# A change to a kernel

A Trainium2 kernel in raw Bass. Each change is traced through the code before it is run; then its result is given, and at the end why.

## The inputs

From the reference program:

~~~python
D_MODEL = 2048
BATCH = 1
SEQ = 256
DEPTH = 1
CHUNK = 64
EPS = 1e-6
MIX_WIDTH = D_MODEL
SSD_HEAD_DIM = 64
SSD_INNER = MIX_WIDTH // 2
SSD_HEADS = SSD_INNER // SSD_HEAD_DIM
SSD_GROUPS = 2
SSD_STATE = 128
SSD_CONV = 4
SSD_CONV_DIM = SSD_INNER + 2 * SSD_GROUPS * SSD_STATE
FOX_HEAD_DIM = 64
FOX_INNER = MIX_WIDTH - SSD_INNER
FOX_HEADS = FOX_INNER // FOX_HEAD_DIM
Q_BLOCK = 128
PEER_HEADS = 8
PEER_N_KEYS = 128
PEER_N_EXPERTS = PEER_N_KEYS * PEER_N_KEYS
PEER_KEY_DIM = 256
PEER_TOPK = 16
PEER_TOKEN_BLOCK = 128
IN_SPLITS = (SSD_INNER, SSD_CONV_DIM, SSD_HEADS, FOX_INNER, FOX_INNER, FOX_INNER, FOX_HEADS)
IN_PROJ_DIM = sum(IN_SPLITS)
N_MEM = 256
HEAD_DIM = 128
N_ATTN_HEADS = 8
ATTN_WIDTH = N_ATTN_HEADS * HEAD_DIM
CONV_CH = D_MODEL // 2
MIX_WIDTH_2 = ATTN_WIDTH + CONV_CH
IN_WIDTH = 3 * ATTN_WIDTH + 2 * CONV_CH
CONV_K = 31
MOBA_BLOCK = 256
MOBA_TOPK = 3
Q_CHUNK = 64
N_BUCKETS = 32
MAX_DISTANCE = 2048
N_CROSS_HEADS = 4
CROSS_HEAD_DIM = 128
def setup_inputs(seed=0):
    out = dict(first_inputs(seed))
    for name, value in second_inputs(seed + 1).items():
        if name != "x":
            out[name + "_2"] = value
    return out
def setup_inputs(seed=0):
    import zlib
    import numpy as np
    out = dict(_drawn_inputs(seed))
    spreads = {}
    factors = {'g_mix_2': 5.426,
     'conv_b_2': 3.152,
     'conv_ln_g_2': 5.822,
     'conv_ln_b_2': 6.466,
     'g_cross_2': 8.0,
     'g_mem_2': 8.0,
     'g_mlp_2': 9.465,
     'g_final_2': 7.911}
    for name, (base, spread) in spreads.items():
        noise = np.random.default_rng([zlib.crc32(name.encode()), seed]).standard_normal(out[name].shape)
        drawn = base * np.exp(spread * noise) if base else spread * noise
        out[name] = __import__('jax').numpy.asarray(drawn.astype(out[name].dtype))
    for name, factor in factors.items():
        out[name] = (out[name] * factor).astype(out[name].dtype)
    return out
~~~

## The kernel

This version passes the check below. Parts that the changes do not touch are left out, as marked.

~~~python
import numpy as np
import concourse.bass as bass
from concourse import mybir
from concourse.alu_op_type import AluOpType as ALU
from contextlib import ExitStack
F32 = mybir.dt.float32
F32R = mybir.dt.float32r
U32 = mybir.dt.uint32
ACT = mybir.ActivationFunctionType
AX = mybir.AxisListType
P = 128
D = 2048
# ... lines 13 to 15 left out
UNIT = 2048
EPS = 1e-6
RAW = 4
SPLIT = 2
# ... lines 20 to 33 left out
STREAM += [("u0", "F", 16), ("u1", "F", 16), ("e0", "F", 16), ("e1", "F", 16)]
# ... lines 35 to 42 left out
UNIT0, ROUND0 = {}, {}
_u = _g = 0
for _name, _kind, _n in STREAM:
    UNIT0[_name], ROUND0[_name] = _u, _g
# ... lines 47 to 66 left out
        self.eng, self.sem, self.n, self.loops = eng, sem, 0, []
# ... lines 68 to 72 left out
    def do(self, inst):
        self.did(inst)
        self.wait()
# ... lines 76 to 89 left out
def build(nc, x_in, mem_in, stream, cols_in, consts_in, rows_in, wide_in, wdtf_in, keys_in,
          rel_in, onehot_in, u_rows, v_rows, out):
    ctx = ExitStack()
    with ctx:
# ... lines 94 to 103 left out
        def sem(name):
            return ctx.enter_context(nc.semaphore(name))
        raw = sb("raw", [P, RAW, UNIT])
        w_hi = [sb(f"w_hi{i}", [P, UNIT], F32R) for i in range(SPLIT)]
        w_lo = [sb(f"w_lo{i}", [P, UNIT], F32R) for i in range(SPLIT)]
# ... lines 109 to 167 left out
        cand = at("cand", [P, 2, TT, 256], F32, work_at + 24576)
        onehot = at("onehot", [P, PICKS, TOPK], F32, work_at + 24576)
        pick_a = at("pick_a", [P, 8, P], F32, work_at + 24576)
        pick_b = at("pick_b", [P, 8, P], F32, work_at + 28672)
        gbuf = at("gbuf", [P, 4, TBLOCKS, 4 * TBLOCK], F32, work_at + 16384)
        pk = work_at + 32768
        top_v = [at(f"top_v{tt}", [P, 16, TOPK], F32, o) for tt, o in enumerate((pk, wdtf_at))]
        top_i = [at(f"top_i{tt}", [P, 16, TOPK], U32, o + 1024) for tt, o in enumerate((pk, wdtf_at))]
        top_f = at("top_f", [P, 16, TOPK], F32, pk + 2048)
        sc = at("sc", [P, TT, PEER_HEADS, TOPK], F32, pk + 3072)
        pos = [at(f"pos{tt}", [P, PEER_HEADS, TOPK], U32, pk + o) for tt, o in enumerate((4096, 12928))]
        posab = at("posab", [P, 2, PICKS], U32, pk + 4608)
        posf = at("posf", [P, 2, PICKS], F32, pk + 5632)
        picked = at("picked", [P, TT, 3, PICKS], F32, pk + 6656)
        pickT = at("pickT", [P, 3, T], F32, pk + 9728)
        gsum = at("gsum", [P, TT, PEER_HEADS], F32, pk + 12800)
        first = at("first", [P, PEER_HEADS], F32, pk + 12864)
        qT = at("qT", [P, 16, T], F32, a2_at)
        keys = at("keys", [P, 16, P], F32, a2_at + 16384)
        s_sb = [at("s_sb0", [P, 16, P], F32, a2_at + 24576), at("s_sb1", [P, 16, P], F32, work_at + 16384)]
        stage = at("stage", [P, 2, PEER_KEYS, TBLOCK], F32, a2_at + 16384)
        e0_both = at("e0_both", [P, 2, 8192], F32R, a2_at + 16384)
        act1 = at("act1", [P, KT, T], F32, a2_at)
        E1_SPAN, E1_HI = 24064, 20480
        e1_both = at("e1_both", [P, E1_SPAN], F32R, a2_at)
        brev = at("brev", [P, ATTN_HEADS, T], F32, a1_at)
        gate = at("gate", [P, 2, T], F32, a1_at + 8192)
        relT = at("relT", [ATTN_HEADS, REL + 1], F32, a1_at + 10240)
        oneh_sb = at("oneh_sb", [BUCKETS, REL], F32, a1_at + 12288)
        rel_sb = at("rel_sb", [BUCKETS, ATTN_HEADS], F32, a1_at + 14336)
        q2 = at("q2", [P, ATTN_HEADS, T], F32, a1_at + 16384)
        val = at("val", [P, CONV_TILES, T], F32, a1_at + 24576)
        conv = at("conv", [P, CONV_TILES, T], F32, work_at)
        k2 = at("k2", [P, ATTN_HEADS, T], F32, work_at + 8192)
        v2 = at("v2", [P, TT, 1024], F32, work_at + 8192)
        ln_buf = at("ln_buf", [P, 2, T], F32, wdtf_at)
        accT = at("accT", [P, KT, T], F32, x_at)
        got = at("got", [P, 2, D], F32, work_at)
        wide2 = at("wide2", [P, D], F32, work_at + 8192)
        h_rows = at("h_rows", [P, D], F32, pk)
        acc_rows = at("acc_rows", [P, D], F32, pk)
        xm = at("xm", [P, TT, D], F32, work_at + 16384)
        mem = at("mem", [P, TT, D], F32, work_at)
        wide_l = at("wide_l", [P, D], F32, pk)
        ckT = at("ckT", [P, 4, T], F32, work_at + 40960)
        cv = at("cv", [P, TT, 512], F32, work_at + 34816)
        junk_part = at("junk_part", [P, 512], F32, work_at + 45056)
        cqT = at("cqT", [P, 4, T], F32, work_at + 24576)
        norm = at("norm", [P, TT, D], F32, work_at)
        bank = [psum(f"bank{i}") for i in range(8)]
        raw_full = [sem(f"raw_full{i}") for i in range(RAW)]
        hi_done = sem("hi_done")
        split_done = sem("split_done")
        mm_done = sem("mm_done")
        mm_part = sem("mm_part")
        bank_free = sem("bank_free")
        dve_own = sem("dve_own")
# ... lines 225 to 230 stand in the diff
        lmean_done = sem("lmean_done")
        norm_dve = sem("norm_dve")
        norm_act = sem("norm_act")
        fsq_done = sem("fsq_done")
        fmean_done = sem("fmean_done")
        fin_act = sem("fin_act")
        y_final = sem("y_final")
        s_rel = sem("s_rel")
        sq_done = sem("sq_done")
        rs_done = sem("rs_done")
        normed = sem("normed")
        tr_done = sem("tr_done")
        tmp_full = sem("tmp_full")
        tmp_split = sem("tmp_split")
        a2_ready = sem("a2_ready")
        wd_done = sem("wd_done")
        s_sp = sem("s_sp")
        dtf_done = sem("dtf_done")
        sp_dve = sem("sp_dve")
        sp_act = sem("sp_act")
        s_cum = sem("s_cum")
        cum_dve = sem("cum_dve")
        pad_done = sem("pad_done")
        s_row = [sem(f"s_row{i}") for i in range(4)]
        conv_done = sem("conv_done")
        xbc_done = sem("xbc_done")
        cb_done = sem("cb_done")
        cbm_done = sem("cbm_done")
        xs_done = sem("xs_done")
        xdt_done = sem("xdt_done")
        arow_done = sem("arow_done")
        seg_done = sem("seg_done")
        exp_done = sem("exp_done")
        m_done = sem("m_done")
        y_done = sem("y_done")
        y_out = sem("y_out")
        ysq_done = sem("ysq_done")
        ms_done = sem("ms_done")
        rv_done = sem("rv_done")
        rt_done = sem("rt_done")
        at_s = sem("at_s")
        at_max = sem("at_max")
        at_exp = sem("at_exp")
        at_p = sem("at_p")
        at_t = sem("at_t")
        at_tc = sem("at_tc")
        at_o = sem("at_o")
        at_oc = sem("at_oc")
        resid = sem("resid")
        s_wide = sem("s_wide")
        s_keys = sem("s_keys")
        sk_done = sem("sk_done")
        sk_copied = sem("sk_copied")
        sm_dve = sem("sm_dve")
        sm_act = sem("sm_act")
        picks_done = sem("picks_done")
        pickT_psum = sem("pickT_psum")
# ... lines 288 to 293 left out
        g_full = [sem(f"g_full{i}") for i in range(4)]
        s_xd = sem("s_xd")
        idx_done = sem("idx_done")
        s_idx = sem("s_idx")
        s_rows = sem("s_rows")
        rows_done = sem("rows_done")
        s_got = [sem(f"s_got{i}") for i in range(2)]
        got_used = sem("got_used")
        row_act = sem("row_act")
        s_xm = sem("s_xm")
        sel_done = sem("sel_done")
        sel_added = sem("sel_added")
        acc_turned = sem("acc_turned")
        acc_merged = sem("acc_merged")
        xsq_done = sem("xsq_done")
        y_ready = sem("y_ready")
        ysq2_done = sem("ysq2_done")
        mean_done = sem("mean_done")
        root_done = sem("root_done")
        pow_set = sem("pow_set")
        g_used = sem("g_used")
        s_relT = sem("s_relT")
        relT_done = sem("relT_done")
        s_relw = sem("s_relw")
        s_brev = sem("s_brev")
        e1_ready = sem("e1_ready")
        pair_copied = sem("pair_copied")
        pair_sum = sem("pair_sum")
        gated = sem("gated")
        cv_done = sem("cv_done")
        mu_done = sem("mu_done")
        cen_done = sem("cen_done")
        csq_done = sem("csq_done")
        var_done = sem("var_done")
        cn_done = sem("cn_done")
        cn_silu = sem("cn_silu")
        cn_hi = sem("cn_hi")
        seg_raw = sem("seg_raw")
        s_mem = sem("s_mem")
        s_out = sem("s_out")
        fin = sem("fin")
        gates_d = nc.dram_tensor("gates_scratch", (TBLOCKS, P, PEER_KEYS * TBLOCK), F32, kind="Internal").ap()
        x_d = nc.dram_tensor("x_scratch", (T, D), F32, kind="Internal").ap()
        rel_d = nc.dram_tensor("rel_scratch", (ATTN_HEADS, 512), F32, kind="Internal").ap()
        NORMS = ["ln1", "ln2", "gmem", "gcross", "gmlp", "final"]
        NQ = {n: i for i, n in enumerate(NORMS)}
        SQ = {n: i for i, n in enumerate(n for n in NORMS if n not in ("ln2", "final"))}
        OUT1_FREE, DOWN_FREE = 4 * ROUND0["out1"] + 4, 4 * ROUND0[f"down{FF_ROUNDS - 1}"] + 4
        BUILDS = ["ln1", "ln2"] + [f"u{r}" for r in range(2, PEER_ROUNDS)] + ["gmem", "gmix", "gcross", "gmlp"]
        BUILDS += [f"up{r}" for r in range(FF_ROUNDS)]
        BQ = {n: 16 * i for i, n in enumerate(BUILDS)}
        TRQ = {n: 16 * i for i, n in enumerate(n for n in BUILDS if n[0] != "u")}
        RING = {n: 2 if n == "gmem" else 4 for n in NORMS + ["gmix"]}
        BUILT = {n: a2 if n in ("gmix", "gcross") else a1 for n in NORMS + ["gmix"]}
        RU, RB, RT = 32, 24, 16
        EB = 32
        GROUPS = TD // 4
# ... lines 351 to 356 stand in the diff
            return e0_both[:, half, k * T:k * T + TD]
        def e1_tile(half, k):
            at0 = k * T if half else E1_HI + k * TD
            return e1_both[:, at0:at0 + TD]
        def e1_pair(k):
            hi = e1_tile(0, k)
            return bass.AP(tensor=hi.tensor, offset=hi.offset,
                           ap=[[E1_SPAN, P], [k * T - E1_HI - k * TD, 2], [1, TD]])
        PART = 3 * UNIT // 4
        JOBS_U, JOBS_E = (1, 4, 7, 10, 13), tuple(range(0, 16, 2))
        JOB_AT, _n = {}, 0
        for _r in range(2, PEER_ROUNDS - 1):
            for _kind, _ks in (("u", JOBS_U), ("e", JOBS_E)):
                for _k in _ks:
                    if _n < 2 * GJ:
                        JOB_AT[_kind, _r, _k] = _n
                        _n += 1
        assert _n == 2 * GJ
        ROW_ACT_AT = next(at for at, n in JOB_AT.items() if n == GJ)
        HEAD0 = {"fox": 0, "moba": FOX_HEADS, "cross": FOX_HEADS + ATTN_HEADS}
        CAUSAL = dict(segs=[(0, P), (P, 2 * P)], turns=[(0, 0), (P, P), (2 * P, 2 * P)],
                      pv=[(0, 0, 2 * P, 0), (1, 2 * P, P, P)], width=3 * P)
        FULL = dict(segs=[(0, 2 * P), (2 * P, 2 * P)], turns=[(0, 0), (2 * P, P), (P, 2 * P), (3 * P, 3 * P)],
                    pv=[(0, 0, 2 * P, 0), (1, 2 * P, 2 * P, 0)], width=4 * P)
        FOX = dict(CAUSAL, name="fox", heads=FOX_HEADS, d=64, masked=True, p=fox_p, slots=4, t=fox_t, t_slots=2,
                   s_banks=[4], o_banks=[7, 5], heads_out=2, dst=a2, kt=Z_TILES)
        MOBA = dict(CAUSAL, name="moba", heads=ATTN_HEADS, d=P, masked=True, p=moba_p, slots=3, t=moba_t, t_slots=8,
                    s_banks=[4], o_banks=[7, 4], heads_out=1, dst=a1, kt=0)
        CROSS = dict(FULL, name="cross", heads=CROSS_HEADS, d=P, masked=False, p=cross_p, slots=2, t=cross_t, t_slots=2,
                     s_banks=[4, 5], o_banks=[7], heads_out=1, dst=a2, kt=0)
        OUT0 = {"fox": 0, "moba": FOX_HEADS // 2, "cross": FOX_HEADS // 2 + ATTN_HEADS}
        MIX_STEPS = 38
        MIX_ORDER = [8, 9, 10, 11, 0, 1, 2, 3, 4, 5, 6, 7]
        SSD_AT = 8
        FOX_AT = 19
        MIX2_STEPS = 48
        HEAD2_AT = 18
        OUT2_AT = {37: (0, 1), 38: (2, 3), 41: (4, 5, 6, 7)}
        KEYS_AT = {2 * h + 3: h for h in range(PEER_HEADS)}
        WQ_STEPS = 18
        CROSS_STEPS = CROSS_HEADS + 4
        TAP_ORDER = [(i, d) for p in range(0, CONV_TILES, 2) for d in range(CONV_K) for i in (p, p + 1)]
        TAPS = [0] * 4 + [8] * 14 + [6] * 16 + [8] * 5 + [0] * 9
        assert len(TAPS) == MIX2_STEPS and sum(TAPS) == CONV_TILES * CONV_K
        TAPS_TO = [sum(TAPS[:s]) for s in range(MIX2_STEPS + 1)]
        CONV_END = [next(s for s in range(MIX2_STEPS) if TAPS_TO[s + 1] > TAP_ORDER.index((i, CONV_K - 1)))
                    for i in range(CONV_TILES)]
        LN_AT = CONV_END[-1] + 1
        block = ctx.enter_context(nc.Block())
        @block.sync
        def _(sp_eng):
            eng = nc.sync
            for tt in range(TT):
                eng.dma_start(x[:, tt, :], x_in[tt * P:(tt + 1) * P, :]).then_inc(s_x[tt], 16)
            for j in range(RAW):
                eng.dma_start(raw[:, j, :], stream[j, :, :]).then_inc(raw_full[j], 16)
            with eng.Fori(1, UNITS // RAW) as g:
                for j in range(RAW):
                    eng.wait_ge(split_done, g * RAW + (j - RAW + 1))
                    eng.dma_start(raw[:, j, :], stream[bass.ds(g * RAW + j, 1), :, :].rearrange("a p n -> p (a n)"))\
                        .then_inc(raw_full[j], 16)
            for half in range(2):
                hs = slice(half * 1024, half * 1024 + 1024)
                eng.wait_ge(fin, half + 1)
                eng.dma_start(out[0:P, hs], x[:, 0, hs]).then_inc(s_out, 16)
                eng.wait_ge(fin_act, half + 1)
                eng.dma_start(out[P:T, hs], x[:, 1, hs]).then_inc(s_out, 16)
            eng.wait_ge(s_out, 64)
        @block.gpsimd
        def _(pool):
            eng = nc.gpsimd
            own = Steps(eng, pool_own)
            eng.dma_start(cols[:, :], cols_in).then_inc(s_small, 16)
            eng.dma_start(consts[:, :], consts_in).then_inc(s_small, 16)
            eng.dma_start(wdtf[:, :, :], wdtf_in).then_inc(s_dtf, 16)
            eng.dma_start(rows[:, :], rows_in.partition_broadcast(P)).then_inc(s_dtf, 16)
            own.do(eng.memset(stat[:, 12:14], -0.5))
            eng.memset(half_pow[:, :], -0.5).then_inc(pow_set, 1)
            def rsqrt(name):
                eng.wait_ge(sq_done, TT * (SQ[name] + 1))
                own.do(eng.tensor_scalar(stat[:, 4:6], stat[:, 0:2], 1.0 / D, EPS, ALU.mult, ALU.add))
                root = eng.tensor_tensor(stat[:, 2:4], stat[:, 4:6], stat[:, 12:14], ALU.pow)
                if name == "gcross":
                    own.do(root)
                    root = eng.tensor_scalar(stat[:, 14:16], stat[:, 2:4], -1.0, None, ALU.mult)
                if name == "gmlp":
                    own.do(root)
                    root = eng.tensor_tensor(stat[:, 14:16], stat[:, 2:4], stat[:, 2:4], ALU.mult)
                root.then_inc(rs_done, 1)
            for tt in range(TT):
                eng.wait_ge(sq_done, tt + 1)
                own.do(eng.tensor_scalar(stat[:, 4 + tt:5 + tt], stat[:, tt:tt + 1], 1.0 / D, EPS, ALU.mult, ALU.add))
                eng.tensor_tensor(stat[:, 2 + tt:3 + tt], stat[:, 4 + tt:5 + tt], stat[:, 12 + tt:13 + tt], ALU.pow).then_inc(rs_first, 1)
            eng.wait_ge(rs_first, TT)
            eng.sem_inc(rs_done, 1)
            eng.wait_ge(s_sp, 2)
            for half, p0 in ((0, 64), (1, 0)):
                for c in (half, 2 + half):
                    own.do(eng.memset(qk_pad[p0:p0 + 64, :, c, :], 0.0))
                eng.memset(qk_pad[p0:p0 + 1, :, half, :], 1.0).then_inc(pad_done, 1)
            eng.wait_ge(cum_dve, 1)
            for h in range(FOX_HEADS):
                t, half = h // 2, h % 2
                if t >= 4:
                    eng.wait_ge(at_s, 2 * (t - 4) + 2)
                eng.dma_start(qk_pad[64 - 64 * half:65 - 64 * half, t % 4, 2 + half, :], cumT[h:h + 1, :])\
                    .then_inc(s_row[t % 4], 16)
            eng.wait_ge(lmean_done, 1)
            eng.tensor_tensor(stat[:, 2:4], stat[:, 4:6], stat[:, 12:14], ALU.pow).then_inc(rs_done, 1)
            eng.wait_ge(mm_done, UNIT0["wq"])
            eng.dma_start(keys[:, :, :], keys_in).then_inc(s_keys, 16)
            eng.wait_ge(resid, 2)
            eng.dma_start(x_d.rearrange("(t p) d -> p t d", p=P), x[:, :, :]).then_inc(s_xd, 16)
            eng.wait_ge(s_xd, 16)
            eng.wait_ge(idx_done, 1)
            for c in range(GROUPS_G):
                ps, js = slice(c * G, c * G + G), slice(c * GJ, c * GJ + GJ)
# ... lines 474 to 479 stand in the diff
            def gather(n):
                src = u_rows if n < GJ else v_rows
                eng.indirect_dma_start(got[:, n % 2, :], None, src,
                                       bass.IndirectOffsetOnAxis(ap=row_idx[:, n % GJ:n % GJ + 1], axis=0))\
                    .then_inc(s_got[n % 2], 16)
            for i in range(2):
                eng.wait_ge(g_write[i], 16 * (TBLOCKS // 2))
            load_gates(0, 2)
            load_gates(0, 3)
            for r in range(1, 3):
                for g in range(4):
                    eng.wait_ge(g_used, 16 * (r - 1) + 4 * (g + 1))
                    load_gates(r, g)
            eng.wait_ge(s_idx, 16 * 3 * GROUPS_G)
            eng.wait_ge(mm_done, UNIT0["e1"])
            gather(0)
            eng.dma_start(wide2[:, :], wide_in[2:3, :].partition_broadcast(P)).then_inc(s_rows, 16)
            eng.wait_ge(mm_done, UNIT0["u2"])
            for c in range(GROUPS_G):
                eng.dma_start(h_rows[c * G:c * G + G, :], x_d[0:G, :]).then_inc(s_rows, 16)
            eng.wait_ge(rows_done, 1)
            gather(1)
            for r in range(2, PEER_ROUNDS):
                for kind in "ue":
                    for k in range(16):
                        if kind == "u" and k % 4 == 3 and r < PEER_ROUNDS - 1:
                            eng.wait_ge(g_used, 16 * r + k + 1)
                            load_gates(r + 1, k // 4)
                        n = JOB_AT.get((kind, r, k))
                        if n is not None and n + 2 < 2 * GJ:
                            eng.wait_ge(got_used, n + 1)
                            gather(n + 2)
            eng.wait_ge(got_used, 2 * GJ)
            eng.dma_start(mem[:, :, :], mem_in.rearrange("(t p) d -> p t d", p=P)).then_inc(s_mem, 16)
            rsqrt("gmem")
            eng.dma_start(wide_l[:, :], wide_in[0:1, :].partition_broadcast(P)).then_inc(s_wide, 16)
            eng.wait_ge(g_used, 16 * PEER_ROUNDS)
            eng.dma_start(xm[:, :, :], x_d.rearrange("(t p) d -> p t d", p=P)).then_inc(s_xm, 16)
            eng.wait_ge(pow_set, 1)
            eng.wait_ge(mean_done, 1)
            eng.tensor_tensor(root4[:, :], mean4[:, :], half_pow[:, :], ALU.pow).then_inc(root_done, 1)
            eng.wait_ge(mm_done, UNIT0["vg"] + 1)
            eng.dma_start(rel_sb[:, :], rel_in).then_inc(s_rel, 16)
            eng.dma_start(oneh_sb[:, :], onehot_in).then_inc(s_rel, 16)
            eng.wait_ge(relT_done, 1)
            eng.dma_start(rel_d[:, 0:REL], relT[:, 0:REL]).then_inc(s_relw, 16)
            eng.wait_ge(s_relw, 16)
            hankel = bass.AP(tensor=rel_d.tensor, offset=0, ap=[[1, P], [512, ATTN_HEADS], [1, T]])
            eng.dma_start(brev[:, :, :], hankel).then_inc(s_brev, 16)
            rsqrt("gcross")
            rsqrt("gmlp")
            eng.wait_ge(mm_done, UNIT0["up0"] + 1)
            eng.dma_start(wide[:, :], wide_in[1:2, :].partition_broadcast(P)).then_inc(s_wide, 16)
            eng.wait_ge(fmean_done, 1)
            eng.tensor_tensor(stat[:, 2:4], stat[:, 4:6], stat[:, 12:14], ALU.pow).then_inc(rs_done, 1)
        @block.scalar
        def _(act):
            eng = nc.scalar
            def hi(landed, k):
                eng.wait_ge(raw_full[k % RAW], landed)
                eng.activation(w_hi[k % SPLIT][:, :], raw[:, k % RAW, :], ACT.Copy).then_inc(hi_done, 1)
            def ahead(u, *loops):
                k = u + 2
                eng.wait_ge(mm_done, lin(u + 1, *loops))
                hi(lin(16 * (k // RAW + 1), *((v, n * 16 // RAW) for v, n in loops)), k)
            def ahead_first(u):
                k = u + 2
                eng.wait_ge(mm_part, u - UNIT0["e0"] + 1)
                eng.wait_ge(raw_full[k % RAW], 16 * (k // RAW + 1))
                eng.activation(w_hi[k % SPLIT][:, 0:PART], raw[:, k % RAW, 0:PART], ACT.Copy)
            def ahead_rest(u):
                k = u + 2
                eng.wait_ge(mm_done, u + 1)
                eng.activation(w_hi[k % SPLIT][:, PART:UNIT], raw[:, k % RAW, PART:UNIT], ACT.Copy).then_inc(hi_done, 1)
# ... lines 554 to 598 left out
            def head_exp(a, i):
                h = HEAD0[a["name"]] + i
                eng.wait_ge(at_max, h + 1)
                for q, (c, n) in enumerate(a["segs"]):
# ... lines 603 to 619 left out
            eng.sem_inc(bank_free, 4)
# ... lines 621 to 627 left out
            for j in range(SPLIT):
# ... lines 629 to 743 left out
            for k in range(16):
                u, groups = UNIT0["u1"] + k, GATES_UNIT.get(k, [])
# ... lines 746 to 906 left out
        def _(dve):
            eng = nc.vector
            own = Steps(eng, dve_own)
            def lo(done, k):
                eng.wait_ge(hi_done, done)
                eng.tensor_tensor(w_lo[k % SPLIT][:, :], raw[:, k % RAW, :], w_hi[k % SPLIT][:, :].bitcast(F32),
                                  ALU.subtract).then_inc(split_done, 1)
            def ahead(u, *loops):
                lo(lin(u + 3, *loops), u + 2)
            def split(dst, kt, src, sig, ap=None):
# ... lines 917 to 919 left out
                eng.tensor_tensor(l, src, h.bitcast(F32), ALU.subtract).then_inc(sig, 1)
            def scaled_lo(name, kt):
                dst = BUILT[name]
                eng.wait_ge(tmp_full, BQ[name] + kt + 1)
                eng.scalar_tensor_tensor(dst[1][:, kt, :], bank[4 + kt % RING[name]][:, 0:T], col(name, kt),
                                         dst[0][:, kt, :].bitcast(F32), ALU.mult, ALU.subtract).then_inc(tmp_split, 1)
# ... lines 926 to 983 left out
            def head_max(a, i):
# ... lines 985 to 989 left out
                for q, (c, n) in enumerate(a["segs"]):
# ... lines 991 to 1003 left out
            def head_norm(a, i):
# ... lines 1005 to 1007 left out
                for q, (c, n) in enumerate(a["segs"]):
# ... lines 1009 to 1019 left out
            eng.tensor_tensor(wd[1][:, :, :], wdtf[:, :, :], wd[0][:, :, :].bitcast(F32), ALU.subtract).then_inc(wd_done, 1)
            for j in range(SPLIT):
# ... lines 1022 to 1085 left out
            def segments(h):
# ... lines 1087 to 1090 left out
                for k, (dst, src, bias) in enumerate([(0, 0, 0), (P, P, 2), (T, P, 1)]):
# ... lines 1092 to 1094 left out
                eng.sem_inc(seg_done, 1)
# ... lines 1096 to 1204 left out
                        continue
                    if one is not None and k == 0:
                        eng.wait_ge(sk_copied, TT * (one + 1))
                    if two is not None and k == 0:
                        sums(two)
                    best8(k, (key_rows(one) if one is not None else []) + (pair_rows(two) if two is not None else []))
                if s < 16:
                    ahead(UNIT0["wq"] + s)
                else:
                    fill()
            for tt in range(TT):
                own.did(eng.tensor_copy(top_f[:, :, :], top_i[tt][:, :, :]))
                tf = top_f[:, :, :].rearrange("p (h two) k -> p h two k", two=2)
                own.did(eng.tensor_copy(first[:, :], sc[:, tt, :, 0]))
                pf = pos[tt][:, :, :].rearrange("p h k -> p (h k)")
                own.did(eng.tensor_scalar(posab[:, 0, :], pf, 4, None, ALU.logical_shift_right))
                own.did(eng.tensor_scalar(posab[:, 1, :], pf, 15, None, ALU.bitwise_and))
                own.wait()
                eng.tensor_tensor(sc[:, tt, :, :], sc[:, tt, :, :],
                                  first[:, :].unsqueeze(2).to_broadcast([P, PEER_HEADS, TOPK]),
                                  ALU.subtract).then_inc(sm_dve, 1)
                own.do(eng.tensor_copy(posf[:, :, :], posab[:, :, :]))
                for half in range(2):
                    if waiting:
                        fill()
                    own.do(eng.tensor_tensor(onehot[:, :, :], C("iota", 0, TOPK).unsqueeze(1).to_broadcast([P, PICKS, TOPK]),
                                             posf[:, half, :].unsqueeze(2).to_broadcast([P, PICKS, TOPK]), ALU.is_equal))
                    oh = onehot[:, :, :].rearrange("p (h k) a -> p h k a", h=PEER_HEADS)
                    own.do(eng.tensor_tensor(oh, oh, tf[:, :, half, :].unsqueeze(2).to_broadcast([P, PEER_HEADS, TOPK, TOPK]),
                                             ALU.mult))
                    if waiting:
                        fill()
                    own.do(eng.tensor_reduce(picked[:, tt, half, :], onehot[:, :, :], AX.X, ALU.add))
            while waiting:
                fill()
            for tt in range(TT):
                eng.wait_ge(sm_act, tt + 1)
                own.do(eng.tensor_reduce(gsum[:, tt, :], sc[:, tt, :, :], AX.X, ALU.add))
                own.do(eng.reciprocal(gsum[:, tt, :], gsum[:, tt, :]))
                eng.tensor_tensor(picked[:, tt, 2, :].rearrange("p (h k) -> p h k", h=PEER_HEADS), sc[:, tt, :, :],
                                  gsum[:, tt, :].unsqueeze(2).to_broadcast([P, PEER_HEADS, TOPK]), ALU.mult)\
                    .then_inc(picks_done, 1)
            own.do(eng.scalar_tensor_tensor(pick_f[:, :], picked[0:G, 0, 0, :], float(PEER_KEYS), picked[0:G, 0, 1, :],
                                            ALU.mult, ALU.add))
            eng.tensor_copy(pick_idx[:, :], pick_f[:, :]).then_inc(idx_done, 1)
            eng.wait_ge(pickT_psum, 1)
            own.did(eng.tensor_copy(pickT[:, 0:2, :].rearrange("p a t -> p (a t)"), bank[6][:, :]))
            own.did(eng.tensor_copy(pickT[:, 2, :], bank[7][:, 0:T]))
            own.wait()
            def picks(q):
                if q >= 2:
                    eng.wait_ge(g_mm, 4 * (q - 1))
                j = 4 * (q % 2)
                eng.tensor_tensor(pick_b[:, j:j + 4, :], C("iota").unsqueeze(1).to_broadcast([P, 4, P]),
                                  pickT[:, 1, G + 4 * q:G + 4 * q + 4].unsqueeze(2).to_broadcast([P, 4, P]),
                                  ALU.is_equal).then_inc(ohb_done, 1)
                for i in range(4):
# ... lines 1262 to 1271 stand in the diff
            def blocks(ap):
                return ap.rearrange("p (b t) -> p b t", t=TBLOCK)
            def weigh(tile, g, j):
                eng.tensor_tensor(blocks(tile), blocks(tile), gates_of(g, j), ALU.mult).then_inc(g_used, 1)
            def gated0(g):
                if g >= 2:
                    eng.wait_ge(g_full[g], 16)
                for j in range(4):
                    weigh(act0[:, 4 * g + j, 0:TD], g, j)
                if g % 2 == 0:
                    eng.wait_ge(g_write[g // 2], 16 * (TBLOCKS // 2))
                for n in range(4 * g, 4 * g + 4):
                    eng.wait_ge(g_used, n + 1)
                    own.did(eng.tensor_copy(e0_tile(0, n), act0[:, n, 0:TD]))
                own.wait()
                for n in range(4 * g, 4 * g + 4):
                    eng.tensor_tensor(e0_tile(1, n), act0[:, n, 0:TD], e0_tile(0, n).bitcast(F32), ALU.subtract)\
                        .then_inc(a2_ready, 1)
            def gated1(k):
                if k == 0:
                    eng.wait_ge(s_idx, 16 * 3 * GROUPS_G)
                if k % 4 == 0:
                    eng.wait_ge(g_full[k // 4], 16 * (1 + (k >= 8)))
                weigh(act1[:, k, 0:TD], k // 4, k % 4)
                eng.wait_ge(g_used, 16 + k + 1)
                own.do(eng.tensor_copy(e1_tile(0, k), act1[:, k, 0:TD]))
                eng.tensor_tensor(e1_tile(1, k), act1[:, k, 0:TD], e1_tile(0, k).bitcast(F32), ALU.subtract)\
                    .then_inc(e1_ready, 1)
            def accumulate(r, k):
                eng.wait_ge(mm_done, UNIT0[f"e{r}"] + k + 1)
                acc = accT[:, k, G:T]
                if r == 0:
                    if k == 0:
                        eng.wait_ge(s_xd, 16)
                    own.do(eng.tensor_copy(acc, bank[k % 4][:, 0:TD]))
                else:
                    own.do(eng.tensor_tensor(acc, bank[k % 4][:, 0:TD], acc, ALU.add))
                eng.tensor_tensor(acc, bank[k % 4][:, TD:2 * TD], acc, ALU.add).then_inc(bank_free, 1)
            def pair_add(r, k):
                n, j = 16 * (r - 2) + k + 1, k % 4
                eng.wait_ge(pair_copied, n)
                eng.tensor_tensor(tmp[:, j, 0:TD], tmp[:, j, 0:TD], bank[j][:, 0:TD], ALU.add).then_inc(pair_sum, 1)
                eng.wait_ge(pair_sum, n)
                eng.sem_inc(bank_free, 1)
            def gating(r, k):
                g, j = k // 4, k % 4
                t = tmp[:, j, 0:TD]
                if j == 0:
                    eng.wait_ge(g_full[g], 16 * (r + (g >= 2)))
                eng.wait_ge(tmp_full, BQ[f"u{r}"] + k + 1)
                weigh(t, g, j)
                eng.wait_ge(g_used, 16 * r + k + 1)
                own.do(eng.tensor_copy(a2[0][:, k, 0:TD], t))
                eng.tensor_tensor(a2[1][:, k, 0:TD], t, a2[0][:, k, 0:TD].bitcast(F32), ALU.subtract).then_inc(tmp_split, 1)
            def job(n):
                rows_got = got[:, n % 2, :]
                if n == GJ:
                    eng.wait_ge(row_act, 1)
                    own.do(eng.tensor_tensor(row_gate[:, :], row_gate[:, :], row_dot[:, :], ALU.mult))
                eng.wait_ge(s_got[n % 2], 16 * (n // 2 + 1))
                if n < GJ:
                    inst = eng.tensor_tensor_reduce(rows_got, rows_got, h_rows[:, :], 1.0, 0.0, ALU.mult, ALU.add, row_dot[:, n:n + 1])
                elif n == GJ:
                    inst = eng.tensor_scalar(acc_rows[:, :], rows_got, row_gate[:, 0:1], None, ALU.mult)
                else:
                    eng.wait_ge(got_used, n)
                    inst = eng.scalar_tensor_tensor(acc_rows[:, :], rows_got, row_gate[:, n - GJ:n - GJ + 1], acc_rows[:, :],
                                                    ALU.mult, ALU.add)
                inst.then_inc(got_used, 1)
            def sel_add():
                eng.wait_ge(sel_done, 1)
                eng.tensor_copy(accT[:, :, 0:G], bank[4][:, :].rearrange("p (k g) -> p k g", g=G)).then_inc(sel_added, 1)
            def merge(c):
                for tt in range(TT):
                    eng.wait_ge(acc_turned, 2 * c + tt + 1)
                    xs = xm[:, tt, c * 512:c * 512 + 512]
                    eng.tensor_tensor(xs, bank[6 + tt][:, :], xs, ALU.add).then_inc(acc_merged, 1)
            def widen(c):
                if c == 0:
                    eng.wait_ge(s_wide, 16)
                for tt in range(TT):
                    eng.wait_ge(xsq_done, 2 * c + tt + 1)
                    xs = xm[:, tt, c * 512:c * 512 + 512]
                    eng.tensor_tensor(xs, xs, wide_l[:, c * 512:c * 512 + 512], ALU.mult).then_inc(y_ready, 1)
            def means():
                eng.wait_ge(ysq2_done, 4 * TT)
                own.do(eng.tensor_reduce(mean4[:, :], psq[:, :, :, :].rearrange("p w t c -> p (w t) c"), AX.X, ALU.add))
                own.do(eng.tensor_scalar(mean4[:, :], mean4[:, :], 1.0 / D, None, ALU.mult))
                own.do(eng.tensor_scalar(mean4[:, 0:2], mean4[:, 0:2], EPS, None, ALU.add))
                eng.scalar_tensor_tensor(mean4[:, 2:4], mean4[:, 0:2], EPS, mean4[:, 2:4], ALU.mult, ALU.add).then_inc(mean_done, 1)
            u1 = UNIT0["u1"]
            eng.wait_ge(g_early, TBLOCKS)
            gated0(0)
            for k in range(LAST_GROUP, 16):
                ahead(u1 + k)
                if k == LAST_GROUP:
                    gated0(1)
                if k in (LAST_GROUP + 1, LAST_GROUP + 2):
                    gated0(k - LAST_GROUP + 1)
            for k in range(16):
                accumulate(0, k)
                ahead(UNIT0["e0"] + k)
                gated1(k)
            for k in range(16):
                accumulate(1, k)
                ahead(UNIT0["e1"] + k)
            for r in range(2, PEER_ROUNDS):
                for k in range(16):
                    pair_add(r, k)
                    if k < 15:
                        ahead(UNIT0[f"u{r}"] + k)
                    gating(r, k)
                    if k == 15:
                        ahead(UNIT0[f"u{r}"] + k)
                    if (r, k) == (2, 1):
                        eng.wait_ge(s_rows, 16 * (1 + GROUPS_G))
                        eng.tensor_tensor(h_rows[:, :], h_rows[:, :], wide2[:, :], ALU.mult).then_inc(rows_done, 1)
                        eng.wait_ge(rows_done, 1)
                    if ("u", r, k) in JOB_AT:
                        job(JOB_AT["u", r, k])
                    if (r, k) == (PEER_ROUNDS - 1, 5):
                        sel_add()
                    if (r, k) == (PEER_ROUNDS - 1, 11):
                        normalise("gmem", mem, mem)
                for k in range(16 if r < PEER_ROUNDS - 1 else 0):
                    accumulate(r, k)
                    ahead(UNIT0[f"e{r}"] + k)
                    if ("e", r, k) in JOB_AT:
                        job(JOB_AT["e", r, k])
            for j in range(16):
                if j == 0:
                    scaled_lo("gmem", 0)
                if j < 15:
                    scaled_lo("gmem", j + 1)
                accumulate(7, j)
                ahead(UNIT0["e7"] + j)
                if j in (6, 10, 14):
                    if j == 6:
                        eng.wait_ge(s_xm, 16)
                    merge((j - 6) // 4)
                if j in (7, 11, 15):
                    widen((j - 7) // 4)
            merge(3)
            widen(3)
            means()
            for j in range(8):
                if 3 <= j < 7:
                    for kt in range(4 * (j - 3), 4 * (j - 3) + 4):
                        scaled_lo("gmix", kt)
                ahead(UNIT0["ck"] + j)
                if j == 0:
                    eng.wait_ge(root_done, 1)
                    for tt in range(TT):
                        eng.tensor_scalar(norm[:, tt, :], xm[:, tt, :], root4[:, 2 + tt:3 + tt], None, ALU.mult).then_inc(normed, 1)
# ... lines 1426 to 1442 left out
            for s in range(MIX2_STEPS):
# ... lines 1444 to 1458 left out
                if s == LN_AT:
                    eng.wait_ge(mu_done, CONV_TILES)
                    own.do(eng.tensor_scalar(ln_buf[:, 1, :], bank[5][:, 0:T], 1.0 / 1024, None, ALU.mult))
                    for i in range(CONV_TILES):
                        eng.tensor_tensor(conv[:, i, :], conv[:, i, :], ln_buf[:, 1, :], ALU.subtract).then_inc(cen_done, 1)
# ... lines 1464 to 1471 left out
                for n in (4, 5):
                    for i in range(4 * (n - 4), 4 * (n - 4) + 4) if s == LN_AT + n else ():
                        eng.wait_ge(cn_hi, i + 1)
                        eng.tensor_tensor(a1[1][:, ATTN_HEADS + i, :], conv[:, i, :],
                                          a1[0][:, ATTN_HEADS + i, :].bitcast(F32), ALU.subtract).then_inc(a2_ready, 1)
# ... lines 1477 to 1506 left out
            def square(r, n0):
                def extra(g, j):
                    eng.wait_ge(tmp_full, lin(n0 + j + 1, (r, RT), (g, 4)))
                    own.do(eng.tensor_tensor(tmp[:, j, :], tmp[:, j, :], bank[j][:, 0:T], ALU.add))
                    eng.sem_inc(bank_free, 1)
# ... lines 1512 to 1543 left out
        def _(pe):
            eng = nc.tensor
            mm = nc.tensor.matmul
            def feature_unit(j, act_t, built=None, between=None, c0=0, c1=T, tile=None, ready=None):
                hi, lo = w_hi[j % SPLIT], w_lo[j % SPLIT]
# ... lines 1549 to 1563 left out
            def paired_unit(j, both, built=None, between=None, c0=0, c1=T, tile=None, ready=None, part=False):
                hi, lo = w_hi[j % SPLIT], w_lo[j % SPLIT]
# ... lines 1566 to 1585 left out
            def feature(name, n, act_t, r=None, built=None, unit=feature_unit, first=0, rb=RB, c0=0, c1=T, tile=None, ready=None):
                u0, b0 = UNIT0[name] + first, 4 * ROUND0[name] + first
                with eng.Fori(0, n // 4) as g:
                    for j in range(4):
                        eng.wait_ge(split_done, lin(u0 + j + 1, (r, RU), (g, 4)))
                        eng.wait_ge(bank_free, lin(b0 + j + 1, (r, rb), (g, 4)))
                        unit(j, act_t, built if j == 0 else None, None, c0, c1, tile, ready if j == 0 else None)
            def row_unit(j, banks, act_t, k0, first, end, tile=None):
                tile = tile or (lambda half, k: act_t[half][:, k, :])
                hi, lo = w_hi[j % SPLIT], w_lo[j % SPLIT]
# ... lines 1596 to 1604 left out
            def row_units(name, pairs, act_t, r=None, ready=None, skip=0, tile=None):
                u0, b0 = UNIT0[name] + 8 * skip, 4 * ROUND0[name] + 4 * skip
                with eng.Fori(0, pairs) as g:
                    for j in range(8):
                        c = j // 4
                        eng.wait_ge(split_done, lin(u0 + j + 1, (r, RU), (g, 8)))
# ... lines 1611 to 1645 left out
            def head_out(a, i, values):
# ... lines 1647 to 1653 left out
                for m, (kb, src, w, dst) in enumerate(a["pv"]):
# ... lines 1655 to 1662 left out
            for kt in range(KT):
                for n, (w, h) in enumerate([(0, 0), (0, 1), (1, 0)]):
# ... lines 1665 to 1756 left out
            def out1_unit(j):
                c, k = OUT1_ORDER[j]
                eng.wait_ge(split_done, UNIT0["out1"] + j + 1)
# ... lines 1760 to 1765 left out
            def mix_unit(s):
                if s < 8:
                    c = s // 4
                    eng.wait_ge(split_done, UNIT0["v1"] + s + 1)
# ... lines 1770 to 1772 left out
                elif s < 32:
                    eng.wait_ge(split_done, UNIT0["v1"] + s + 1)
# ... lines 1775 to 1794 left out
            for s in range(WQ_STEPS):
# ... lines 1796 to 1808 left out
                if s < 16:
                    eng.wait_ge(split_done, UNIT0["wq"] + s + 1)
# ... lines 1811 to 1829 left out
            for k in range(16):
# ... lines 1831 to 1834 left out
                eng.wait_ge(split_done, UNIT0["u1"] + k + 1)
                eng.wait_ge(bank_free, 4 * ROUND0["u1"] + k + 1)
# ... lines 1837 to 1855 left out
            for k in range(16):
                if k in (2, 3):
                    sel_rows(k - 2)
                eng.wait_ge(split_done, UNIT0["u7"] + k + 1)
# ... lines 1860 to 1869 left out
            for j in range(16):
# ... lines 1871 to 1878 left out
                eng.wait_ge(split_done, UNIT0["e7"] + j + 1)
# ... lines 1880 to 1884 left out
            for j in range(8):
# ... lines 1886 to 1890 left out
                eng.wait_ge(split_done, UNIT0["ck"] + j + 1)
# ... lines 1892 to 1930 left out
            def mix2_unit(s):
                eng.wait_ge(split_done, UNIT0["vg"] + s + 1)
# ... lines 1933 to 1957 left out
            for j in range(8, 16):
                c = j // 4
                eng.wait_ge(split_done, UNIT0["out2"] + j + 1)
# ... lines 1961 to 1974 left out
            for s in range(CROSS_STEPS):
# ... lines 1976 to 1982 left out
                if s < CROSS_HEADS:
                    eng.wait_ge(split_done, UNIT0["cq"] + s + 1)
# ... lines 1985 to 1988 left out
            for j in range(4):
                eng.wait_ge(split_done, u0 + j + 1)
# ... lines 1991 to 1995 left out
            for j in range(4):
                eng.wait_ge(split_done, u0 + j + 1)
# ... lines 1998 to 2082 left out
~~~

## The check

Each version is built for the chip and then run in the instruction-level simulator with its race detector on. The run must end, and the outputs must be finite and agree with the reference within bounds. A version can fail by a data race, a semaphore race, a deadlock, NaN or inf, wrong values, a read of memory that it has not written, or a refusal by the build. The simulator fills memory that was never written with NaN and refuses most reads of bytes that still belong to an earlier tile.

## Change 1, to the kernel above

~~~diff
--- before.py
+++ after.py
@@ -225,6 +225,7 @@
         pool_own = sem("pool_own")
         s_x = [sem(f"s_x{tt}") for tt in range(TT)]
         s_small = sem("s_small")
+        lo_dve = sem("lo_dve")
         s_dtf = sem("s_dtf")
         rs_first = sem("rs_first")
         lsq_done = sem("lsq_done")
@@ -351,6 +352,7 @@
         GATES_AFTER = (2, 5, 8, 11, 15)
         GATES_UNIT = {1 + q // 5: [n for n in range(GROUPS) if n // 5 == q // 5] for q in range(GROUPS)}
         LAST_GROUP = max(GATES_UNIT)
+        LO_CUT = 1536
         def e0_pair(k):
             return e0_both[:, :, k * T:k * T + TD]
         def e0_tile(half, k):
@@ -474,6 +476,12 @@
                 eng.dma_start(row_idx[ps, :], pick_idx[:, js]).then_inc(s_idx, 16)
                 eng.dma_start(row_gate[ps, :], picked[0:G, 0, 2, js]).then_inc(s_idx, 16)
                 eng.dma_start(row_rs[ps, :], stat[0:G, 2:3]).then_inc(s_idx, 16)
+            for n, k in enumerate(range(UNIT0["u1"] + 3, UNIT0["u1"] + LAST_GROUP + 2)):
+                eng.wait_ge(hi_done, k + 1)
+                own.do(eng.tensor_tensor(w_lo[k % SPLIT][:, LO_CUT:], raw[:, k % RAW, LO_CUT:],
+                                         w_hi[k % SPLIT][:, LO_CUT:].bitcast(F32), ALU.subtract))
+                eng.wait_ge(lo_dve, n + 1)
+                eng.sem_inc(split_done, 1)
             def load_gates(r, g):
                 src = gates_d[:, :, (16 * r + 4 * g) * TBLOCK:(16 * r + 4 * g + 4) * TBLOCK]
                 eng.dma_start(gbuf[:, g, :, :], src.rearrange("b p n -> p b n")).then_inc(g_full[g], 16)
@@ -1262,10 +1270,17 @@
                     t = G + 4 * q + i
                     eng.tensor_scalar(pick_a[:, j + i, :], C("iota"), pickT[:, 0, t:t + 1], pickT[:, 2, t:t + 1],
                                       ALU.is_equal, ALU.mult).then_inc(oha_done, 1)
+            def lo_left(k):
+                eng.wait_ge(hi_done, k + 1)
+                eng.tensor_tensor(w_lo[k % SPLIT][:, 0:LO_CUT], raw[:, k % RAW, 0:LO_CUT],
+                                  w_hi[k % SPLIT][:, 0:LO_CUT].bitcast(F32), ALU.subtract).then_inc(lo_dve, 1)
             for k in range(1, LAST_GROUP + 1):
                 for n, q in enumerate(GATES_UNIT[k]):
                     if n == min(2, len(GATES_UNIT[k]) - 1):
-                        ahead(UNIT0["u1"] + k - 1)
+                        if k == 1:
+                            ahead(UNIT0["u1"])
+                        else:
+                            lo_left(UNIT0["u1"] + k + 1)
                     picks(q)
             def gates_of(slot, j):
                 return gbuf[:, bass.ds(slot, 1), :, j * TBLOCK:(j + 1) * TBLOCK].rearrange("p a b t -> p (a b) t")
~~~

### Trace

1. The diff, in its order.
 - New semaphore `lo_dve`.
 - New constant `LO_CUT = 1536`, splitting a 2048-column unit into 0:1536 and 1536:2048.
 - Pool: after the `row_idx`/`row_gate`/`row_rs` DMAs, a loop over k from `UNIT0["u1"] + 3` to `UNIT0["u1"] + LAST_GROUP + 1`. It waits `hi_done`, writes `w_lo[k % SPLIT][:, LO_CUT:]`, waits `lo_dve`, and increments `split_done`.
 - DVE: new `lo_left(k)`, writing `w_lo[k % SPLIT][:, 0:LO_CUT]` and incrementing `lo_dve`.
 - DVE: in the gates loop, k == 1 still calls `ahead`, and later k call `lo_left(UNIT0["u1"] + k + 1)`.

2. Sizes. `bank[4]` is viewed as `p (k g)` with 16 k over 512 columns, so G = 32. With T = 256, TD = 224 and `GROUPS = TD // 4` = 56. `GATES_UNIT` maps q // 5 + 1, so q = 55 falls in key 12 and `LAST_GROUP` = 12. Write U for `UNIT0["u1"]`. Pool handles k = U+3 .. U+13, 11 units. DVE handles `lo_left(U+k+1)` for k = 2..12, which is again U+3 .. U+13, 11 units. Key 12 holds one group, `min(2, 0)` = 0, and n = 0 fires once. Each other key has five groups and fires once at n = 2. The counts agree: `lo_dve` ends at 11, and Pool's last wait is `lo_dve >= 11`.

3. Total of `split_done`. DVE's `ahead(U)` performs lo for U+2, bringing it to U+3. Pool adds 11, giving U+14. DVE's later `ahead(U+12)` performs lo for U+14, giving U+15. No unit is skipped or counted twice.

4. Is the new Pool operand set legal? All three operands are SBUF, fp32 or `bitcast(F32)`, with an F32R output, 512 columns each on 128 partitions. The Trainium skill's GPSIMD page forbids PSUM, and none is touched. Subtraction of two tensors is ordinary elementwise work there. Columns 0:1536 and 1536:2048 are disjoint, so the two engines never write the same bytes for one k. This closes.

5. Does Pool reach the loop, or could it deadlock? Before it, Pool waits `idx_done >= 1`, which DVE signals before the `picks` loop, then issues DMAs without waiting on them. In the loop, `hi_done >= k+1` comes from ACT, and `lo_dve` comes from DVE, which itself waits the same `hi_done`. The later `g_write` and `load_gates` lines stand behind the loop. DVE first waits on `g_full` in `gated0(2)`, by which time the loop's inputs have all been issued. No cycle shows in the printed lines.

6. Could Pool overwrite `w_lo` while PE still reads it? For k = U+3, ACT's hi under `ahead(U+1)` waits `mm_done >= U+2`, so unit U+1, the previous user of slot parity, is finished. Pool's `hi_done >= U+4` inherits that order. The exact ACT calls in this region are partly left out, but the old DVE lo relied on the same `hi_done` value. For `raw`, a refill waits for `split_done`, which Pool now raises only after its own read and DVE's.

7. First hand-over, DVE to Pool, at value U+3. Could Pool's first increment come before DVE's increment for U+2? Pool waits `lo_dve >= 1`, raised by `lo_left(U+3)` on completion, and that instruction follows `ahead(U)` on DVE's queue. The PSUM page gives VectorE a strict FIFO, so Pool's increment follows DVE's. This hand-over is ordered by `eng.wait_ge(lo_dve, n + 1)`.

8. Middle trip, k = U+7, n = 4. Pool's `own.do` waits for its write to complete, then `lo_dve >= 5` covers DVE's left part, then `split_done` goes from U+7 to U+8. PE's unit U+7 waits `split_done >= U+8`. Only Pool increments during this stretch, so both halves are covered.

9. Last hand-over, Pool back to DVE. Pool's last trip k = U+13 should bring `split_done` to U+14, the value for `eng.wait_ge(split_done, UNIT0["u1"] + k + 1)` at unit 13. DVE's next incrementing call is `ahead(u1 + k)` at k = `LAST_GROUP` = 12: `lo(U+15, U+14)`, which waits `hi_done >= U+15` and then increments `split_done`. Does anything make it wait for Pool's trip U+13?
 - ACT's hi for U+14, by the form of `ahead(U+12)`, waits `mm_done >= U+13`, that is units through U+12 are done.
 - Unit U+12 waits `split_done >= U+13`, which Pool's trip U+12 supplies. Trip U+13 is not in that chain.
 - DVE itself never waits on `pool_own` or on `split_done` here. `lo_left(U+13)` only raises `lo_dve`.

10. Do the lines between close it? After the gates loop DVE waits `g_early >= TBLOCKS` and runs `gated0(0)`, which waits `g_used` and `g_write[0]`. The Pool block is printed whole up to this point and increments neither `g_early` nor `g_write`; it only waits on `g_write` later. The makers of those are in left-out lines on other engines, and no printed line ties them to Pool's trip U+13. `gated0(1)`, and every `g_full` wait that does depend on Pool passing the loop, comes after `ahead(U+12)`.

11. Consequence. Two increments from different engines, Pool's for U+13 and DVE's for U+14, are unordered. If DVE's lands first, `split_done` reaches U+14, PE's unit U+13 starts, and columns 1536:2048 of `w_lo[(U+13) % 2]` may not be written. The `raw` refill waits count the same values. In likely timing Pool's 512 columns finish long before DVE passes `gated0(0)`, so values would probably be right, but the wait for U+14 can be met by either increment.

12. Weighing. Step 9 is a missing order regardless of timing, and the race detector judges order. The unordered `w_lo` read behind it is the secondary effect of the same ambiguous wait, so the semaphore race is met first. Space, deadlock, operand and count suspicions closed. The forecast is a semaphore race on `split_done` where the work passes back from Pool to DVE, with the remaining doubt in the left-out ACT and PE lines.

Verdict before the run: it fails with a semaphore race (chance of passing: 17 in 100).

### Result

The version failed with a semaphore race.

~~~text
SemaphoreRace: DVE (I-5869) increments semaphore 105:split_done from 106 to 107 and is not ordered after SP (I-20772)'s wait for it >= 106, which can be met by Pool (I-341) (incremented it to 106) and also by this update: on hardware the wait may pass after either.
~~~

## Why change 1 failed

Another version passed the same check. Against the failing version:

~~~diff
--- before.py
+++ after.py
@@ -1377,6 +1377,7 @@
             u1 = UNIT0["u1"]
             eng.wait_ge(g_early, TBLOCKS)
             gated0(0)
+            eng.wait_ge(split_done, u1 + LAST_GROUP + 2)
             for k in range(LAST_GROUP, 16):
                 ahead(u1 + k)
                 if k == LAST_GROUP:
~~~

`LAST_GROUP` is inferred as 12, so Pool's loop covers `UNIT0["u1"] + 3` to `+ 13` and its last `eng.sem_inc(split_done, 1)` gives u1 + 14. The message's 106 then likely makes u1 = 92 and that last unit 105. DVE's next increment of `split_done` is `ahead(u1 + k)` at k = 12. It subtracts unit 106 after `hi_done` >= 107. `lo_left` only raised `lo_dve`, and no printed line makes DVE wait for Pool's last trip, so DVE can supply the 106th count.

The message names SP's wait >= 106. It is likely the refill with g = 27, j = 1: 108 + (1 - 4 + 1) = 106. That refill puts unit 109 into `raw` slot 1, which holds unit 105.

The rule behind the message: an increment that a `>=` wait does not count but that could also meet it must be ordered after that wait or after the increments that the wait counts.

The added `eng.wait_ge(split_done, u1 + LAST_GROUP + 2)` holds DVE until 106 is reached. Only Pool's last increment can supply that, so DVE's goes to 107 afterwards. This is a real order and a cure. By the code a chip could be harmed: an early 106 lets SP overwrite `raw` under Pool's subtraction and lets PE read unfinished columns of `w_lo[1]`. That needs Pool to be late, and it is not run.

The trace in hindsight. The forecast was right. Step 9 decided it: "DVE itself never waits on `pool_own` or on `split_done` here", with Pool giving u1 + 14 and DVE u1 + 15, which fits the message's 106 and 107. Step 11 illustrated the race with PE's wait and only touched the `raw` refill, which is likely the wait that the message names. Step 2 inferred G from a view and took T = 256 without showing where it comes from. Steps 6, 9 and 10 leaned on left-out ACT lines and on the unseen makers of `g_early` and `g_write`. The result settles that none of those orders Pool's last trip before DVE. The early read of `w_lo` in step 11 has the same cause, and the passing version no longer has it.

To carry over. When increments of one counting semaphore move to another engine for a stretch, check both hand-overs: the next increment by the engine that takes the count back must be ordered after the other's last increment, or after each wait that counts that one and not its own.
